# A change to a kernel

A Trainium2 kernel in raw Bass. Each change is traced through the code before it is run; then its result is given, and at the end why.

## The inputs

From the reference program:

~~~python
D_MODEL = 1024
BATCH = 1
SEQ = 256
DEPTH = 2
CHUNK = 64
HEAD_DIM = 64
N_HEADS_ATTN = 8
N_IDX_HEADS = 4
IDX_DIM = 64
TOPK_MAX = 256
Q_BLOCK = 64
N_HEADS_RET = 4
N_HEADS_MLSTM = 4
CONV_WIDTH = 4
ROPE_THETA = 10000.0
N_EXPERTS = 16
N_GROUPS = 4
EXPERTS_PER_GROUP = N_EXPERTS // N_GROUPS
TOP_K_EXPERTS = 2
D_FF_EXPERT = 256
LN_EPS = 1e-5
MIX_ATTN = N_HEADS_ATTN * HEAD_DIM
MIX_RET = N_HEADS_RET * HEAD_DIM
MIX_MLSTM = N_HEADS_MLSTM * HEAD_DIM
D_MIX = MIX_ATTN + MIX_RET + MIX_MLSTM
DEEPNORM_ALPHA = (2.0 * DEPTH) ** 0.25
DEEPNORM_BETA = (8.0 * DEPTH) ** -0.25
SPLIT_SIZES = (
    MIX_ATTN, MIX_ATTN, MIX_ATTN,
    N_IDX_HEADS * IDX_DIM, IDX_DIM, N_IDX_HEADS,
    MIX_RET, MIX_RET, MIX_RET, MIX_RET,
    MIX_MLSTM, MIX_MLSTM, MIX_MLSTM, MIX_MLSTM,
    N_HEADS_MLSTM, N_HEADS_MLSTM,
)
IN_PROJ_WIDTH = sum(SPLIT_SIZES)
SPLIT_OFFSETS = tuple(int(v) for v in np.cumsum((0,) + SPLIT_SIZES)[:-1])
SPLIT_POINTS = SPLIT_OFFSETS[1:]
BLOCK = 128
def setup_inputs(seed=0):
    out = dict(first_inputs(seed))
    for name, value in second_inputs(seed + 1).items():
        if name != "x":
            out[name + "_2"] = value
    return out
def setup_inputs(seed=0):
    import zlib
    import numpy as np
    out = dict(_drawn_inputs(seed))
    spreads = {}
    factors = {'i_bias': 64.0,
     'conv_b': 4.193,
     'lam_k1_2': 5.04,
     'lam_q2_2': 3.417,
     'lam_k2_2': 3.135,
     'gmlp_ln_b_2': 5.255,
     'swa_sinks_2': 4.212,
     'g_ple_gate_2': 4.403}
    for name, (base, spread) in spreads.items():
        noise = np.random.default_rng([zlib.crc32(name.encode()), seed]).standard_normal(out[name].shape)
        drawn = base * np.exp(spread * noise) if base else spread * noise
        out[name] = __import__('jax').numpy.asarray(drawn.astype(out[name].dtype))
    for name, factor in factors.items():
        out[name] = (out[name] * factor).astype(out[name].dtype)
    return out
~~~

## The kernel

This version passes the check below. Parts that the changes do not touch are left out, as marked.

~~~python
from contextlib import ExitStack
import concourse.bass as bass
from concourse import mybir
import numpy as np
F32 = mybir.dt.float32
F32R = mybir.dt.float32r
I32 = mybir.dt.int32
ALU = mybir.AluOpType
ACT = mybir.ActivationFunctionType
AX = mybir.AxisListType
P = 128
D = 1024
SEQ = 256
TT = SEQ // P
KT = D // P
DEPTH = 2
HD = 64
HALF = HD // 2
N = 512
# ... lines 20 to 25 left out
TWO_PI = 2.0 * np.pi
ROUND = 12582912.0
# ... lines 28 to 54 left out
GS = 4
# ... lines 56 to 59 left out
TABLES = 6
COLUMNS = 11
FIRST = [("a", l) for l in range(DEPTH)]
# ... lines 63 to 68 stand in the diff
WIN = [(t, g) for t in range(TT) for g in range(WG)]
PAIRS = [("diff", s) for s in range(len(DIFF))] + [("win", s) for s in range(len(WIN))]
PAIR_SLOTS = 3
FEATURE_STEPS = (3, 5, 7, 8)
DURING = (
    {1: ("ada", 10), 2: ("ada", 11), 4: ("next", 0), 5: ("next", 1), 6: ("next", 2), 7: ("next", 3), 9: ("next", 6),
     10: ("next", 7), 12: ("next", 8), 13: ("next", 9)},
    {1: ("ada", 10), 2: ("ada", 11)},
# ... lines 77 to 80 left out
def ring_order():
    order = []
    for l, s in enumerate(FIRST):
# ... lines 84 to 103 left out
B_ADA, LN_MIX_G, LN_MIX_B, LN_FFN_G, LN_FFN_B = 0, 96, 112, 128, 144
G_MIX, G_FFN, G_PLE, B_SP, CONV_W, CONV_B = 160, 176, 192, 208, 216, 248
CONST = {}
_at = 0
for _name, _w in (("ident", P), ("invf", HALF), ("first4", NG), ("first16", NE), ("shared", 0)):
    CONST[_name] = _at
    _at += _w
C_SHARED = _at
# ... lines 112 to 115 left out
def constants():
# ... lines 117 to 124 left out
    c1 = np.zeros((P, C1_W), np.float32)
# ... lines 126 to 131 left out
    c2 = np.zeros((P, C2_W), np.float32)
# ... lines 133 to 143 left out
class Done:
    def __init__(self, sem, known):
        self.sem, self.known, self.n, self.stage, self.marks = sem, known, 0, None, {}
    def begin(self, stage):
        self.stage = stage
        self.also("begin")
    def step(self, name=None, stage=None):
        self.n += 1
        if name is not None:
            self.also(name, stage)
        return 1
    def also(self, name, stage=None):
        stage = stage or self.stage
        assert (stage, name) not in self.marks, (stage, name)
        self.marks[stage, name] = self.n
    def of(self, stage, name):
        return self.known[stage, name] if self.known else 1
    def at(self, by, name):
        return self.of(by.stage, name)
    def now(self):
        return self.n
class Ring:
# ... lines 166 to 169 left out
        for c, (stage, name) in enumerate(order):
# ... lines 171 to 174 left out
    def sem(self, stage, name):
        return self.sems[self.slot(stage, name)]
    def level(self, stage, name):
        return self.count[stage, name]
# ... lines 179 to 181 left out
def program(nc, ins, out, known):
    ctx = ExitStack()
    with ctx:
        def sb(name, shape, dt=F32):
            return ctx.enter_context(nc.sbuf_tensor(name, shape, dt))
        def sb_parts(name, shape):
            with nc.sbuf_tensor(name, shape, F32) as whole:
                pass
            return whole, ctx.enter_context(nc.sbuf_tensor(f"{name}_parts", shape, F32R))
        def sem(name):
            return ctx.enter_context(nc.semaphore(name))
# ... lines 193 to 198 left out
        cshared = sb("cshared", [P, C_SHARED])
# ... lines 200 to 203 left out
        ones = sb("ones", [P, SEQ])
        pcol = sb("pcol", [P, 2 * P])
        cosf = sb("cosf", [P, TT, HD])
        sinf = sb("sinf", [P, TT, HD])
        cact = sb("cact", [P, KT])
# ... lines 209 to 215 left out
        prm = ex[:, 1, 0:2 * P].rearrange("p (a n) -> p a n", a=2)
        small = sb("small", [P, SMALL])
        tmp = sb("tmp", [P, 2, N])
        arena, arena_parts = sb_parts("arena", [P, ARENA])
        ident = cshared[:, 0:P]
# ... lines 221 to 224 left out
        def buf(*shape, of=arena):
            size = int(np.prod(shape))
            a = of[:, used[0]:used[0] + size]
            used[0] += size
            assert used[0] <= ARENA, used[0]
            if len(shape) == 2:
                a = a.rearrange("p (a b) -> p a b", a=shape[0])
            elif len(shape) == 3:
                a = a.rearrange("p (a b c) -> p a b c", a=shape[0], b=shape[1])
# ... lines 234 to 240 left out
        psum = ctx.enter_context(nc.psum_tensor("psum", [P, 8, N], F32))
        tensor_done, vector_done, scalar_done = sem("tensor_done"), sem("vector_done"), sem("scalar_done")
        g_landed = [sem(f"g_landed{i}") for i in range(GS)]
        d_landed = [sem(f"d_landed{i}") for i in range(DS)]
        start_loaded, x_loaded, tables_loaded = sem("start_loaded"), sem("x_loaded"), sem("tables_loaded")
# ... lines 246 to 251 stand in the diff
        V = Done(vector_done, known.get("V"))
        A = Done(scalar_done, known.get("A"))
        S = Done(None, known.get("S"))
        G = Ring(g_landed, GS, ring_order())
        DN = Ring(d_landed, DS, down_order())
        def gslot(stage, name):
            return gring[:, G.slot(stage, name)]
        def dslot(stage, name):
            return dring[:, DN.slot(stage, name)]
        def g_rest(stage, name):
            return gring_rest[:, G.slot(stage, name)]
# ... lines 263 to 286 left out
        bank_of, on_bank = {}, {}
        turn = [0]
        def take(name, reader, bank=None, pair=False):
            if bank is None:
                bank = turn[0] + (turn[0] % 2 if pair else 0)
                bank %= 6
                turn[0] = (bank + (2 if pair else 1)) % 6
            banks = (bank, bank + 1) if pair else (bank,)
            for done, stage, mark in dict.fromkeys(on_bank[b] for b in banks if b in on_bank):
                pe.wait_ge(done.sem, done.of(stage, mark))
            for b in banks:
                on_bank[b] = (reader, T.stage, ("read", name))
            bank_of[T.stage, name] = (bank, pair)
            return psum[:, bank:bank + 2, :] if pair else psum[:, bank, :]
        def bank(E, name):
            b, pair = bank_of[E.stage, name]
            return psum[:, b:b + 2, :] if pair else psum[:, b, :]
# ... lines 304 to 313 left out
        acc = tmp
# ... lines 315 to 362 left out
        posf = sc(TT)
# ... lines 364 to 369 left out
        posi = sb("posi", [P, TT], I32)
# ... lines 371 to 379 left out
        def transposed(tag, src, t, at, ready=None):
# ... lines 381 to 400 left out
        def token_product(ps, t, w, n, ks=range(KT)):
# ... lines 402 to 447 left out
        def pe_experts(ne, stage, sums=lambda e: None):
# ... lines 449 to 475 left out
            first = stage[0] == "a"
# ... lines 477 to 491 left out
            if first:
# ... lines 493 to 499 left out
        def pe_first(l):
            stage = FIRST[l]
            T.begin(stage)
            turn[0] = 0
            def mix_sum(c, place=None):
                ps = take(("sum", f"ada{c}"), V, place)
                pe.wait_ge(vector_done, V.at(T, ("acc", f"ada{c}")))
                s = (EARLY[l] + MIXING[l]).index(c) % 2
                if c in GATES:
                    last = nc.tensor.matmul(ps, ones[:, 0:P], acc[:, s, :], start=True, stop=True)
                else:
# ... lines 511 to 516 stand in the diff
                c = DURING[l][e - 1][1]
                order = sorted(DURING[l])
                i = order.index(e - 1)
                pe.wait_ge(vector_done, V.at(T, ("acc", during(l, e - 1))))
                pe.wait_ge(vector_done, V.at(T, ("hidT", e, 0)))
                pe.sem_inc(waited)
                if c in GATES:
                    last = nc.tensor.matmul(psum[:, 2, :], ones[:, 0:P], acc[:, i % 2, :], start=True, stop=True)
                else:
                    for j in range(N // P):
# ... lines 527 to 540 stand in the diff
                if name == "idx":
                    wait_features("hT", t)
                    pe.sem_inc(waited)
                ps = take((name, t), V if name in ("idx", "aq", "ak") else A)
                token_product(ps, t, gslot(stage, name), N_IDX if name == "idx" else N).then_inc(tensor_done, T.step((name, t)))
            def half_in_proj(name, t, q):
                if q == 0:
                    if t == 0:
                        pe.wait_ge(G.sem(stage, name), G.level(stage, name))
                    take((name, t), V if name == "rqk" else A, 5)
                last = token_product(bank(T, (name, t)), t, gslot(stage, name), N, range(4 * q, 4 * q + 4))
# ... lines 552 to 554 left out
            def transposed_rope(name, t, blocks, place=None):
                pe.wait_ge(vector_done, V.at(T, ("rope", name, t)))
                ps = take((name, "T", t), A, place)
                src = roped[:, rope_slot[name, t] % 3, :]
                for b in range(blocks):
                    last = nc.tensor.transpose(ps[:, b * P:(b + 1) * P], src[:, b * P:(b + 1) * P], ident)
                last.then_inc(tensor_done, T.step((name, "T", t)))
            def index_scores(t):
                nk = (t + 1) * P
                ps = take(("idxS", t), A, pair=True)
                if t == 0:
                    pe.sem_inc(waited)
# ... lines 567 to 573 left out
            def mqk(b):
                if b == 0:
                    pe.wait_ge(G.sem(stage, "mqk"), G.level(stage, "mqk"))
# ... lines 577 to 809 left out
        def pe_second(l):
# ... lines 811 to 958 left out
            pe.sem_inc(waited)
# ... lines 960 to 970 left out
            pe.wait_ge(DN.sem(stage, "up"), DN.level(stage, "up"))
            pe.wait_ge(scalar_done, A.at(T, "pT"))
            pe.sem_inc(waited)
# ... lines 974 to 988 left out
                            wait_weights(f"pg{h}", q)
                        last = half_tokens(ps, t, f"pg{h}", h_hi3, q)
                    last.then_inc(tensor_done, T.step(("pg", t, h)))
# ... lines 992 to 1004 stand in the diff
                pe_second(l)
        def ts(o, a, s1, s2, op0, op1=None):
            if op1 is None:
                return nc.vector.tensor_scalar(o, a, s1, None, op0)
            return nc.vector.tensor_scalar(o, a, s1, s2, op0, op1)
        def tt(o, a, b, op):
            return nc.vector.tensor_tensor(o, a, b, op)
        def stt(o, a, s, b, op0, op1):
            return nc.vector.scalar_tensor_tensor(o, a, s, b, op0, op1)
        def vmax(o, a):
            return nc.vector.tensor_reduce(o, a, AX.X, ALU.max)
        def vsum(o, a):
# ... lines 1017 to 1030 stand in the diff
            i = {0: 0, 1: 1, 3: 2, 4: 3}[c // 2]
            at = 4 * (c % 2)
            dve.wait_ge(tensor_done, T.at(V, ("sum", name)))
            tt(mod[i][:, at:at + 4], ps, pcol[:, B_ADA + 48 * l + 4 * c:B_ADA + 48 * l + 4 * c + 4], ALU.add).then_inc(vector_done, V.step(("read", ("sum", name))))
            dve.wait_ge(vector_done, V.now())
        def sum_gate(c, ps, name, number):
            dve.wait_ge(tensor_done, T.at(V, ("sum", name)))
            dve.wait_ge(gate_bias_loaded, 16 * number)
            dve.sem_inc(waited)
            g = gb[:, c % 2 * N:(c % 2 + 1) * N]
            stt(g, ps, 1.0, g, ALU.add, ALU.add).then_inc(vector_done, V.step(("read", ("sum", name))))
            dve.wait_ge(vector_done, V.now())
        def fold(which, g, b, m_scale, m_shift):
            scale, shift = folded[which]
            tt(scale, pcol[:, g:g + KT], m_scale, ALU.mult).then_inc(vector_done, V.step())
            tt(shift, pcol[:, b:b + KT], m_scale, ALU.mult).then_inc(vector_done, V.step())
# ... lines 1047 to 1049 left out
        def rope(ps, nh, t, o, name, last_read, space):
# ... lines 1051 to 1055 left out
            for h, g in ((0, 1), (1, 0)):
                sn = sinf[:, t, h * HALF:(h + 1) * HALF].unsqueeze(1).to_broadcast([P, nh, HALF])
                tt(b[:, :, h * HALF:(h + 1) * HALF], heads[:, :, g * HALF:(g + 1) * HALF], sn, ALU.mult).then_inc(vector_done, V.step(last_read if h else None))
# ... lines 1059 to 1061 left out
        def head_variance(name, hn, sq, hs, hv):
            vsum(hs, hn).then_inc(vector_done, V.step())
            dve.wait_ge(vector_done, V.now())
            ts(hs, hs, 1.0 / HD, None, ALU.mult).then_inc(vector_done, V.step())
# ... lines 1066 to 1124 left out
        def chunk_rest(stage, name, q, n=N):
            k = slice(4 * q, 4 * q + 4)
            dve.wait_ge(scalar_done, A.of(stage, ("hi", name, q)))
            tt(g_rest(stage, name)[:, k, 0:n], gslot(stage, name)[:, k, 0:n], rounded(stage, name, q)[:, :, 0:n], ALU.subtract).then_inc(vector_done, V.step(("lo", name, q), stage))
# ... lines 1129 to 1134 left out
        def dve_experts(ne, gated, following, read=lambda e: None, more=lambda e: None):
            def gated_hid(e, t):
                dve.wait_ge(scalar_done, A.at(V, ("silu", e, t)))
                up = psum[:, gu_bank(V.stage, e, t), FE:2 * FE]
                if gated:
                    stt(hid[:, t, :], up, gate[:, t * NE + e:t * NE + e + 1], sact[:, t, :], ALU.mult, ALU.mult).then_inc(vector_done, V.step(("hid", e, t)))
                else:
                    stt(hid[:, t, :], up, scale[:, t:t + 1], sact[:, t, :], ALU.mult, ALU.mult).then_inc(vector_done, V.step(("hid", e, t)))
# ... lines 1143 to 1145 left out
            def hid_rest(e, t):
                hi, lo = hid_T(V.stage, e, t)
                dve.wait_ge(scalar_done, A.at(V, ("hidT", e, t)))
                tt(lo.rearrange("p f n -> p (f n)"), psum[:, 2 + t, 0:FE],
# ... lines 1150 to 1160 left out
            if gated:
                gated_hid(ne - 1, 0)
                down_rest(ne - 1)
                hid_rest(ne - 1, 0)
# ... lines 1165 to 1170 stand in the diff
            in_turn = EARLY[l] + MIXING[l]
            in_experts = sorted(DURING[l])
# ... lines 1173 to 1184 stand in the diff
                columns_of(1)
                ada_of(3)
                columns_of(2)
# ... lines 1188 to 1193 stand in the diff
                    dve.wait_ge(tensor_done, T.of(FIRST[l - 1], (f"dn{t}", NE - 1)))
                    residual(psum[:, 4 + 2 * t, :], t, 0, ("read", ("out", t, 0)))
                    if t:
                        modulated("xT", "hT", 0, scale, shift)
                    residual(psum[:, 5 + 2 * t, :], t, 1, ("read", ("out", t, 1)))
# ... lines 1199 to 1208 left out
                    dve.wait_ge(tensor_done, T.at(V, (slots[i - 3][0], "T", slots[i - 3][1])))
# ... lines 1210 to 1218 left out
            def top_k(t):
# ... lines 1220 to 1222 left out
                for h in range(NI):
                    prev = cblock[:, C1["vis"] + t * SEQ:C1["vis"] + t * SEQ + nk] if h == 0 else w
                    stt(w, rel[:, (h % 2) * 2 + h // 2, 0:nk], iw_of[t][:, h:h + 1], prev, ALU.mult, ALU.add).then_inc(vector_done, V.step(("rel_read", t) if h == NI - 1 else None))
                    dve.wait_ge(vector_done, V.now())
                for r in range(TOPK // 8):
                    dve.sem_inc(waited)
                    nc.vector.max(top8, w).then_inc(vector_done, V.step())
                    dve.wait_ge(vector_done, V.now())
                    dve.sem_inc(waited)
# ... lines 1232 to 1271 left out
            def gate_rows():
                dve.wait_ge(tensor_done, T.at(V, "gatesT"))
                ps = bank(V, "gatesT")
                ts(g4[:, 0, :], ps[0:NR, 0:SEQ], ibias[0:NR, l:l + 1], None, ALU.add).then_inc(vector_done, V.step())
                dve.wait_ge(vector_done, V.now())
                ts(g4[:, 1, :], ps[0:NR, SEQ:2 * SEQ], fbias[0:NR, l:l + 1], None, ALU.add).then_inc(vector_done, V.step(("read", "gatesT")))
                dve.wait_ge(vector_done, V.now())
                stt(g4[:, 5, :], g4[:, 1, :], -1.0, g4[:, 1, :], ALU.mult, ALU.min).then_inc(vector_done, V.step("negabs"))
                dve.wait_ge(vector_done, V.now())
                ts(g4[:, 1, :], g4[:, 1, :], 0.0, None, ALU.min).then_inc(vector_done, V.step())
                dve.wait_ge(vector_done, V.now())
            def conv(b):
# ... lines 1284 to 1286 left out
                taps = [pcol[:, CONV_W + 16 * l + 4 * j + b:CONV_W + 16 * l + 4 * j + b + 1] for j in range(CONV)]
                ts(o, cin[:, b, 0:SEQ], taps[0], pcol[:, CONV_B + 4 * l + b:CONV_B + 4 * l + b + 1], ALU.mult, ALU.add).then_inc(vector_done, V.step())
                dve.wait_ge(vector_done, V.now())
                for j in range(1, CONV):
                    stt(o, cin[:, b, j:j + SEQ], taps[j], o, ALU.mult, ALU.add).then_inc(vector_done, V.step("conv" if b == 3 and j == CONV - 1 else None))
                    dve.wait_ge(vector_done, V.now())
            def gate_sums():
# ... lines 1294 to 1296 left out
                nc.vector.tensor_tensor_scan(g4[:, 1, :], ones[0:NR, 0:SEQ], g4[:, 4, :], 0.0, ALU.mult, ALU.add).then_inc(vector_done, V.step())
                dve.wait_ge(vector_done, V.now())
                tt(g4[:, 2, :], g4[:, 0, :], g4[:, 1, :], ALU.subtract).then_inc(vector_done, V.step())
                dve.wait_ge(vector_done, V.now())
                nc.vector.tensor_tensor_scan(g4[:, 3, :], g4[:, 2, :], g4[:, 2, :], 0.0, ALU.max, ALU.max).then_inc(vector_done, V.step())
                dve.wait_ge(vector_done, V.now())
# ... lines 1303 to 1308 stand in the diff
                rope_chunk("aq", t, NA)
            ada_of(4)
            dve.wait_ge(tables_loaded, 16 * TABLES)
# ... lines 1312 to 1319 left out
            for s in range(len(ATT)):
                if s + 2 < len(ATT):
                    att_in(s + 2)
                if s == 0:
                    sum_gate(4, bank(V, ("sum", "ada4")), "ada4", 2 * l + 1)
                    sum_gate(5, bank(V, ("sum", "ada5")), "ada5", 2 * l + 1)
# ... lines 1326 to 1328 left out
                if s in (1, 2) and l:
                    dve.wait_ge(rows_loaded, rows_count(FIRST[l - 1]))
# ... lines 1331 to 1542 left out
        def dve_second(l):
# ... lines 1544 to 1622 left out
            def pair_in(i):
                tag, s = PAIRS[i]
                t, g = (DIFF if tag == "diff" else WIN)[s]
                if i >= PAIR_SLOTS:
                    before, n = PAIRS[i - PAIR_SLOTS]
# ... lines 1628 to 1792 left out
            if following:
                V.stage = following
                modulated("xT", "hT", 0, pcol[:, G_MIX + KT * (l + 1):G_MIX + KT * (l + 2)])
# ... lines 1796 to 1803 left out
        def _(dve):
            V.begin("start")
            nc.vector.memset(ones[:, :], 1.0).then_inc(vector_done, V.step())
            nc.vector.memset(cin, 0.0).then_inc(vector_done, V.step())
# ... lines 1808 to 1857 stand in the diff
                dve_second(l)
        def activate(o, a, f, **k):
            return nc.scalar.activation(o, a, f, **k)
        def copy(o, a):
            return nc.scalar.activation(o, a, ACT.Copy)
        def rounded_weights(e, qs=range(2)):
            act.wait_ge(G.sem(A.stage, f"gu{e}"), G.level(A.stage, f"gu{e}"))
            w = gslot(A.stage, f"gu{e}")
# ... lines 1866 to 1868 left out
        def rounded_half(stage, name, q, n=N):
            act.wait_ge(G.sem(stage, name), G.level(stage, name))
            before, done, mark = rounded_before(stage, name, q)
            act.wait_ge(done.sem, done.of(before, mark))
            act.sem_inc(waited)
            copy(rounded(stage, name, q)[:, :, 0:n], gslot(stage, name)[:, 4 * q:4 * q + 4, 0:n]).then_inc(scalar_done, A.step(("hi", name, q), stage))
        def modulated_T(tag, name, t, scale, shift=None, hi=None):
# ... lines 1876 to 1878 left out
            for k in range(4, KT):
                o, a = hT[:, k, n], ps[:, (k - 4) * P:(k - 3) * P]
                if shift is None:
                    activate(o, a, ACT.Copy, scale=scale[:, k:k + 1]).then_inc(scalar_done, A.step((name, t, 1) if k == KT - 1 else None))
                else:
                    activate(o, a, ACT.Identity, scale=scale[:, k:k + 1], bias=shift[:, k:k + 1]).then_inc(scalar_done, A.step((name, t, 1) if k == KT - 1 else None))
# ... lines 1885 to 1893 left out
        def act_experts(ne, following, more=lambda e: None, scaled=lambda t: {}, between=lambda e: None):
            def silu(e, t):
                act.wait_ge(tensor_done, T.at(A, (f"gu{t}", e)))
                activate(sact[:, t, :], psum[:, gu_bank(A.stage, e, t), 0:FE], ACT.Silu, **scaled(t)).then_inc(scalar_done, A.step(("silu", e, t)))
            def down_rounded(e):
                act.wait_ge(DN.sem(A.stage, f"dn{e}"), DN.level(A.stage, f"dn{e}"))
                copy(d_hi[e % 2], dslot(A.stage, f"dn{e}")).then_inc(scalar_done, A.step(("d_hi", e)))
            def hid_rounded(e, t):
                act.wait_ge(tensor_done, T.at(A, ("tr", e, t)))
                copy(hid_T(A.stage, e, t)[0].rearrange("p f n -> p (f n)"), psum[:, 2 + t, 0:FE]).then_inc(scalar_done, A.step(("hidT", e, t)))
            first = A.stage[0] == "a"
# ... lines 1905 to 1914 left out
            if first:
# ... lines 1916 to 1921 left out
        def root_of(name, var, *t):
            act.wait_ge(vector_done, V.at(A, (name, "var", *t)))
            activate(var, var, ACT.Sqrt).then_inc(scalar_done, A.step((name, "sqrt", *t)))
            act.wait_ge(scalar_done, A.now())
# ... lines 1926 to 1935 stand in the diff
                    modulated_T("xT", "hT", t, *folded["mix"])
            def row_T(name, dst, blocks, t):
                act.wait_ge(tensor_done, T.at(A, (name, "T", t)))
# ... lines 1939 to 1946 left out
            def relu(t):
# ... lines 1948 to 1952 left out
                for h in range(2):
                    activate(rel[:, 2 * h:2 * h + 2, 0:nk], ps[:, h, :].rearrange("p (i k) -> p i k", i=2)[:, :, 0:nk], ACT.Relu).then_inc(scalar_done, A.step(("rel", t) if h else None))
# ... lines 1955 to 2065 left out
        def sum_squares(name, t, src, junk=junk):
# ... lines 2067 to 2081 left out
        def act_second(l):
# ... lines 2083 to 2136 left out
            def quarter(name, n):
                q, j = divmod(n, 2)
                act.wait_ge(G.sem(stage, name), G.level(stage, name))
                before, done, mark = rounded_before(stage, name, q)
# ... lines 2141 to 2144 left out
            def pair_T(i):
                tag, s = PAIRS[i]
                act.wait_ge(tensor_done, T.at(A, (tag, "PT", s)))
                if i >= 2:
                    before, n = PAIRS[i - 2]
# ... lines 2150 to 2239 left out
            def gated(t, h):
                act.wait_ge(tensor_done, T.at(A, ("pg", t, h)))
                if h == 0:
                    act.wait_ge(vector_done, V.at(A, ("scale", "ple", t)))
                    act.sem_inc(waited)
                activate(y2[:, t, h * N:(h + 1) * N], bank(A, ("pg", t, h)), ACT.Sigmoid, **scaled(t)).then_inc(scalar_done, A.step(("sig", t, h)))
                A.also(("read", ("pg", t, h)))
            def squares(t, h):
                act.wait_ge(vector_done, V.at(A, ("eg", t, h)))
                activate(junk[:, h * N:(h + 1) * N], y2[:, t, h * N:(h + 1) * N], ACT.Square, accum_out=agg[:, 2 * t + h:2 * t + h + 1]).then_inc(scalar_done, A.step((("post", "ple"), "ss", t) if h else None))
# ... lines 2250 to 2255 left out
            if following:
                A.stage = following
                act.wait_ge(vector_done, V.of(stage, ("x", "ple", 0)))
# ... lines 2259 to 2263 left out
            if following:
                A.stage = following
                modulated_T("xT", "hT", 0, pcol[:, G_MIX + KT * (l + 1):G_MIX + KT * (l + 2)], hi=h_hi[1])
# ... lines 2267 to 2270 left out
            if following:
                A.stage = following
                act.wait_ge(vector_done, V.of(stage, ("x", "ple", 1)))
                sum_squares(("pre", "mix"), 1, x)
# ... lines 2275 to 2289 stand in the diff
                act_second(l)
        def load(dst, src, s):
            nc.sync.dma_start(dst, src).then_inc(s, 16)
# ... lines 2293 to 2298 stand in the diff
                return T, (name[:2], 1, int(name[2:]))
            return T, (name, 1)
        def free_slot(stage, name):
            if G.earlier(stage, name) is not None:
                before, used = G.earlier(stage, name)
                done, mark = last_use(before, used)
                sp.wait_ge(done.sem, done.of(before, mark))
                sp.sem_inc(waited)
        def load_ada(stage, name):
            kind, c = ("ada", int(name[3:])) if name.startswith("ada") else ("next", int(name[4:]))
            w = layer("w_ada", FIRST.index(stage) + (kind == "next"))
            free_slot(stage, name)
            load(gslot(stage, name)[:, :, 0:N], by_row(w[:, c * N:(c + 1) * N]), G.sem(stage, name))
        def load_gate_bias(l, c):
            load(gb[:, :], ins["b_ada"][l:l + 1, c * N:(c + 2) * N].rearrange("a n -> (a n)").partition_broadcast(P), gate_bias_loaded)
        def load_halves(stage, name, gate_w, up_w):
            free_slot(stage, name)
            load(gslot(stage, name)[:, :, 0:FE], gate_w, G.sem(stage, name))
            load(gslot(stage, name)[:, :, FE:2 * FE], up_w, G.sem(stage, name))
        def load_down(stage, name, src):
            if DN.earlier(stage, name) is not None:
                before, used = DN.earlier(stage, name)
                if stage[0] == "b" and name in ("dn0", "dn1"):
                    sp.wait_ge(tensor_done, T.at(S, ("wo", 1, 0)))
                else:
                    sp.wait_ge(tensor_done, T.of(before, ("dn1", int(used[2:]))))
                sp.sem_inc(waited)
            load(dslot(stage, name), src, DN.sem(stage, name))
        def load_first(stage):
            wi = layer("w_in_2", SECOND.index(stage))
            free_slot(stage, "avcv")
            for a, c0, n in ((0, 768, 384), (384, IN2 - P, P)):
                load(gslot(stage, "avcv")[:, :, a:a + n], by_row(wi[:, c0:c0 + n]), G.sem(stage, "avcv"))
        def sp_first(l):
# ... lines 2333 to 2345 left out
            for name in names[:names.index("gu0")]:
                if name in CHUNKS1:
                    free_slot(stage, name)
                    c0, c1 = CHUNKS1[name]
# ... lines 2350 to 2391 left out
        def sp_second(l):
# ... lines 2393 to 2403 left out
            if l == 0:
                sp.wait_ge(vector_done, V.of(FIRST[-1], ("o_cat", "ret")))
                load(cblock[:, 0:C2_W], ins["c_second"], const_loaded)
                sp.wait_ge(tensor_done, T.of(FIRST[-1], ("gu1", NE - 2)))
            else:
                sp.wait_ge(tensor_done, T.of(SECOND[l - 1], ("pg", 1, 1)))
            sp.sem_inc(waited)
# ... lines 2411 to 2422 left out
            else:
                sp.wait_ge(vector_done, V.of(SECOND[l - 1], ("x", "ple", 1)))
# ... lines 2425 to 2428 left out
            for h in range(2):
                free_slot(stage, f"wo{h}")
                load(gslot(stage, f"wo{h}")[:, :, 0:N], by_row(wo[:, h * N:(h + 1) * N]), G.sem(stage, f"wo{h}"))
# ... lines 2432 to 2437 left out
            for h in range(2):
                free_slot(stage, f"pg{h}")
                load(gslot(stage, f"pg{h}")[:, :, 0:N], by_row(wg[:, h * N:(h + 1) * N]), G.sem(stage, f"pg{h}"))
            load_down(stage, f"dn{NF - 1}", by_row(wd[(NF - 1) * FE:NF * FE, :]))
            sp.wait_ge(vector_done, V.at(S, ("x", "mix", 1)))
            load(rows[:, 0, :], layer("g_ple_post_2", l).partition_broadcast(P), rows_loaded)
            load_down(stage, "up", by_row(layer("w_ple_up_2", l)))
        @block.sync
        def _(sp):
# ... lines 2447 to 2468 stand in the diff
                sp_second(l)
            for t in range(TT):
                sp.wait_ge(vector_done, V.of(SECOND[-1], ("x", "ple", t)))
# ... lines 2472 to 2474 left out
_INS = ["x", "c", "positions", "w_ada", "b_ada", "w_in", "i_bias", "f_bias", "conv_w", "conv_b", "w_out", "ln_mix_g",
        "ln_mix_b", "w_router", "b_router", "w_gate", "w_up", "w_down", "ln_ffn_g", "ln_ffn_b", "p_2", "g_pre_mix_2",
        "w_in_2", "lam_q1_2", "lam_k1_2", "lam_q2_2", "lam_k2_2", "g_diff_sub_2", "gmlp_ln_g_2", "gmlp_ln_b_2",
        "w_spatial_2", "b_spatial_2", "swa_sinks_2", "w_out_2", "g_post_mix_2", "g_pre_ffn_2", "w_ffn_in_2",
        "w_ffn_out_2", "g_post_ffn_2", "w_ple_up_2", "w_ple_gate_2", "g_ple_gate_2", "g_ple_post_2"]
def kernel(**inputs):
    import concourse.bacc as _bacc
    from concourse.bass_utils import run_bass_kernel_spmd as _run
    arrays = {f"in_{n}": np.ascontiguousarray(inputs[n]) for n in _INS}
    arrays |= {f"in_{n}": a for n, a in constants().items()}
    def build(known):
        nc = _bacc.Bacc("TRN2", target_bir_lowering=False, num_devices=1)
        ins = {n[3:]: nc.dram_tensor(n, a.shape, mybir.dt.from_np(a.dtype), kind="ExternalInput").ap()
# ... lines 2488 to 2494 left out
~~~

## The check

Each version is built for the chip and then run in the instruction-level simulator with its race detector on. The run must end, and the outputs must be finite and agree with the reference within bounds. A version can fail by a data race, a semaphore race, a deadlock, NaN or inf, wrong values, a read of memory that it has not written, or a refusal by the build. The simulator fills memory that was never written with NaN and refuses most reads of bytes that still belong to an earlier tile. The race detector takes semaphore waits and drains, with what follows from them, as order. Queue order serves between TensorE's matmuls and transposes, except in the row-tile case below; on another engine it does not order a compute instruction's write after an earlier compute instruction's read, whatever the distance. It also counts as data races, when nothing orders them, two engines on one PSUM bank and 32-partition quadrant, reads included; two matmuls from different row tiles of one tiling mode into one bank and quadrant; and two Pool instructions in which different Q7 cores both read or both write the same 16 partitions, the cores being counted from each operand's start partition. A wait on an engine's compute instruction covers its earlier compute instructions. Most reads of SBUF or PSUM bytes last written under another tensor's name are refused, padding included.

## Change 1, to the kernel above

~~~diff
--- before.py
+++ after.py
@@ -63,6 +63,7 @@
 SECOND = [("b", l) for l in range(DEPTH)]
 GATES = (4, 5, 10, 11)
 EARLY = ((0, 1, 2, 3), ())
+EARLY_K = KT // 2
 MIXING = ((4, 5, 6, 7, 8, 9), (4, 5))
 IN_DOWN = ("avcv", "aq", "ak", "buv", "cqk", "wo0")
 DIFF = [(t, h) for t in range(TT) for h in range(DH)]
@@ -246,6 +247,7 @@
         columns_loaded, params_loaded = sem("columns_loaded"), sem("params_loaded")
         gate_bias_loaded = sem("gate_bias_loaded")
         gains_loaded, rows_loaded = sem("gains_loaded"), sem("rows_loaded")
+        positions_loaded = sem("positions_loaded")
         const_loaded, stored, waited = sem("const_loaded"), sem("stored"), sem("waited")
         known = known or {}
         T = Done(tensor_done, known.get("T"))
@@ -511,6 +513,25 @@
                     for j in range(N // P):
                         last = nc.tensor.matmul(ps[:, j:j + 1], acc[:, s, j * P:(j + 1) * P], ones[:, 0:1], start=True, stop=True)
                 last.then_inc(tensor_done, T.step(("sum", f"ada{c}")))
+            def early_product(c):
+                ps = take(("sum", f"ada{c}"), V)
+                pe.wait_ge(G.sem(stage, f"ada{c}"), G.level(stage, f"ada{c}"))
+                w = gslot(stage, f"ada{c}")
+                for j in range(N // P):
+                    for k in range(EARLY_K):
+                        nc.tensor.matmul(ps[:, j:j + 1], w[:, k, j * P:(j + 1) * P], cact[:, k:k + 1], start=(j, k) == (0, 0), stop=False)
+            def early_sum(c):
+                ps = bank(T, ("sum", f"ada{c}"))
+                pe.wait_ge(vector_done, V.at(T, ("acc", f"ada{c}")))
+                for j in range(N // P):
+                    last = nc.tensor.matmul(ps[:, j:j + 1], acc[:, c % 2, j * P:(j + 1) * P], ones[:, 0:1], start=False, stop=j == N // P - 1)
+                last.then_inc(tensor_done, T.step(("sum", f"ada{c}")))
+            def columns():
+                pe.wait_ge(columns_loaded, 16 * COLUMNS)
+                ps = take("columns", V, 7)
+                for n in range(2):
+                    last = nc.tensor.transpose(ps[:, n * P:(n + 1) * P], prm[:, n, :], ident)
+                last.then_inc(tensor_done, T.step("columns"))
             def expert_sum(e):
                 if e - 1 not in DURING[l]:
                     return
@@ -527,14 +548,23 @@
                         last = nc.tensor.matmul(psum[:, 2, j:j + 1], acc[:, i % 2, j * P:(j + 1) * P], ones[:, 0:1], start=True, stop=True)
                 last.then_inc(tensor_done, T.step(("sum", during(l, e - 1))))
             if l == 0:
-                mix_sum(0)
-                mix_sum(1)
+                pe.wait_ge(vector_done, V.of("start", "cact"))
+                turn[0] = 1
+                early_product(0)
+                columns()
+                early_sum(0)
+                early_product(1)
+                early_sum(1)
                 pe.wait_ge(x_loaded, 16)
+                pe.sem_inc(waited)
             transposed("xT", x, 0, 4, ("xn", "in", 0) if l else None)
             if l == 0:
+                early_product(2)
+                early_sum(2)
+                early_product(3)
+                early_sum(3)
                 transposed("xT", x, 1, 6)
-                mix_sum(2)
-                mix_sum(3)
+                turn[0] = 0
             def in_proj(name, t):
                 if t == 0:
                     pe.wait_ge(G.sem(stage, name), G.level(stage, name))
@@ -992,13 +1022,9 @@
         @block.tensor
         def _(pe):
             T.begin("start")
-            pe.wait_ge(start_loaded, 16 * 3)
+            pe.wait_ge(start_loaded, 16 * 2)
             nc.tensor.transpose(psum[:, 0, 0:KT], c8, ident[0:KT, 0:KT]).then_inc(tensor_done, T.step("c"))
-            pe.wait_ge(columns_loaded, 16 * COLUMNS)
-            for n in range(2):
-                last = nc.tensor.transpose(psum[:, 1, n * P:(n + 1) * P], prm[:, n, :], ident)
-            last.then_inc(tensor_done, T.step("columns"))
-            on_bank[0], on_bank[1] = (V, "start", "cact"), (V, "start", "columns")
+            on_bank[0] = (V, "start", "cact")
             for l in range(DEPTH):
                 pe_first(l)
             for l in range(DEPTH):
@@ -1017,14 +1043,14 @@
             return nc.vector.tensor_reduce(o, a, AX.X, ALU.add)
         def over(col, *shape):
             return col.unsqueeze(2).to_broadcast([P, *shape])
-        def ada(stage, name, s, before):
+        def ada(stage, name, s, before, first=0):
             dve.wait_ge(G.sem(stage, name), G.level(stage, name))
             if before is not None:
                 dve.wait_ge(tensor_done, T.at(V, ("sum", before)))
             w, a = gslot(stage, name), acc[:, s, :]
-            ts(a, w[:, 0, 0:N], cact[:, 0:1], None, ALU.mult).then_inc(vector_done, V.step())
-            dve.wait_ge(vector_done, V.now())
-            for k in range(1, KT):
+            ts(a, w[:, first, 0:N], cact[:, first:first + 1], None, ALU.mult).then_inc(vector_done, V.step())
+            dve.wait_ge(vector_done, V.now())
+            for k in range(first + 1, KT):
                 stt(a, w[:, k, 0:N], cact[:, k:k + 1], a, ALU.mult, ALU.add).then_inc(vector_done, V.step(("acc", name) if k == KT - 1 else None))
                 dve.wait_ge(vector_done, V.now())
         def sum_columns(l, c, ps, name):
@@ -1165,6 +1191,51 @@
                 more(ne - 1)
                 gated_hid(ne - 1, 1)
                 hid_rest(ne - 1, 1)
+        def parameter_columns():
+            dve.wait_ge(tensor_done, T.at(V, "columns"))
+            nc.vector.tensor_copy(pcol[:, :], bank(V, "columns")[:, 0:2 * P]).then_inc(vector_done, V.step(("read", "columns")))
+            dve.wait_ge(vector_done, V.now())
+            bcol = pcol[:, B_ADA:B_ADA + 48 * DEPTH].rearrange("p (l c) -> p l c", l=DEPTH)
+            for c in (8, 32):
+                ts(bcol[:, :, c:c + 8], bcol[:, :, c:c + 8], 1.0, None, ALU.add).then_inc(vector_done, V.step())
+            dve.wait_ge(vector_done, V.now())
+        def rotation(t):
+            if t == 0:
+                dve.wait_ge(positions_loaded, 16)
+                nc.vector.tensor_copy(posf, posi[:, :]).then_inc(vector_done, V.step())
+                dve.wait_ge(vector_done, V.now())
+            invf = cshared[:, CONST["invf"]:CONST["invf"] + HALF]
+            c1 = 6.28125
+            c2 = float(np.float32(np.float16(TWO_PI - c1)))
+            c3 = TWO_PI - c1 - c2
+            ang, k, r = ones[:, P:P + HALF], ones[:, P + HALF:P + 2 * HALF], ones[:, P + 2 * HALF:P + 3 * HALF]
+            ts(ang, invf, posf[:, t:t + 1], None, ALU.mult).then_inc(vector_done, V.step())
+            dve.wait_ge(vector_done, V.now())
+            for cos in (0, 1):
+                ts(k, ang, 1.0 / TWO_PI, 0.25 * cos, ALU.mult, ALU.add).then_inc(vector_done, V.step())
+                dve.wait_ge(vector_done, V.now())
+                ts(k, k, ROUND, None, ALU.add).then_inc(vector_done, V.step())
+                dve.wait_ge(vector_done, V.now())
+                ts(k, k, -ROUND, None, ALU.add).then_inc(vector_done, V.step())
+                dve.wait_ge(vector_done, V.now())
+                stt(r, k, -c1, ang, ALU.mult, ALU.add).then_inc(vector_done, V.step())
+                dve.wait_ge(vector_done, V.now())
+                for c in (c2, c3):
+                    stt(r, k, -c, r, ALU.mult, ALU.add).then_inc(vector_done, V.step())
+                    dve.wait_ge(vector_done, V.now())
+                ts(r, r, np.pi / 2 * cos, None, ALU.add).then_inc(vector_done, V.step())
+                dve.wait_ge(vector_done, V.now())
+                o = (cosf if cos else sinf)[:, t, HALF:HD]
+                ts(o, r, -3.141592, 3.141592, ALU.max, ALU.min).then_inc(vector_done, V.step(("angle", t, cos)))
+                dve.wait_ge(vector_done, V.now())
+            if t == TT - 1:
+                nc.vector.memset(ones[:, P:SEQ], 1.0).then_inc(vector_done, V.step("ones"))
+                dve.wait_ge(vector_done, V.now())
+        def rotation_tables(t):
+            dve.wait_ge(scalar_done, A.at(V, ("trig", t)))
+            nc.vector.tensor_copy(cosf[:, t, 0:HALF], cosf[:, t, HALF:HD]).then_inc(vector_done, V.step())
+            ts(sinf[:, t, 0:HALF], sinf[:, t, HALF:HD], -1.0, None, ALU.mult).then_inc(vector_done, V.step())
+            dve.wait_ge(vector_done, V.now())
         def dve_first(l):
             stage = FIRST[l]
             V.begin(stage)
@@ -1173,12 +1244,14 @@
             def ada_of(c):
                 if c in in_turn:
                     i = in_turn.index(c)
-                    ada(stage, f"ada{c}", i % 2, f"ada{in_turn[i - 2]}" if i >= 2 else None)
+                    ada(stage, f"ada{c}", i % 2, f"ada{in_turn[i - 2]}" if i >= 2 else None, EARLY_K if c in EARLY[l] else 0)
             def columns_of(c):
                 if c in in_turn:
                     sum_columns(l, c, bank(V, ("sum", f"ada{c}"))[:, 0:4], f"ada{c}")
             if l == 0:
                 ada_of(0)
+                parameter_columns()
+                rotation(0)
                 ada_of(1)
                 ada_of(2)
                 columns_of(0)
@@ -1188,6 +1261,7 @@
                 columns_of(3)
                 for t in range(TT):
                     modulated("xT", "hT", t, mod[1], mod[0])
+                rotation(1)
             else:
                 scale, shift = folded["mix"]
                 for t in range(TT):
@@ -1303,6 +1377,8 @@
                 tt(g4[:, 4, :], g4[:, 1, :], g4[:, 3, :], ALU.add).then_inc(vector_done, V.step("bm"))
                 dve.wait_ge(vector_done, V.now())
             for t in range(TT):
+                if l == 0:
+                    rotation_tables(t)
                 rope_chunk("idx", t, NI + 1)
                 scale_iw(t)
             for t in range(TT):
@@ -1808,50 +1884,9 @@
             nc.vector.memset(mv, 1.0).then_inc(vector_done, V.step())
             nc.vector.memset(wr[:, KT * NE:], 0.0).then_inc(vector_done, V.step("wr_pad"))
             dve.wait_ge(vector_done, V.now())
-            dve.wait_ge(start_loaded, 16 * 3)
             dve.wait_ge(scalar_done, A.at(V, "sigc"))
             tt(cact[:, :], cact[:, :], psum[:, 0, 0:KT], ALU.mult).then_inc(vector_done, V.step("cact"))
             dve.wait_ge(vector_done, V.now())
-            dve.wait_ge(tensor_done, T.at(V, "columns"))
-            nc.vector.tensor_copy(pcol[:, :], psum[:, 1, 0:2 * P]).then_inc(vector_done, V.step("columns"))
-            dve.wait_ge(vector_done, V.now())
-            bcol = pcol[:, B_ADA:B_ADA + 48 * DEPTH].rearrange("p (l c) -> p l c", l=DEPTH)
-            for c in (8, 32):
-                ts(bcol[:, :, c:c + 8], bcol[:, :, c:c + 8], 1.0, None, ALU.add).then_inc(vector_done, V.step())
-            dve.wait_ge(vector_done, V.now())
-            nc.vector.tensor_copy(posf, posi[:, :]).then_inc(vector_done, V.step())
-            dve.wait_ge(vector_done, V.now())
-            invf = cshared[:, CONST["invf"]:CONST["invf"] + HALF]
-            c1 = 6.28125
-            c2 = float(np.float32(np.float16(TWO_PI - c1)))
-            c3 = TWO_PI - c1 - c2
-            for t in range(TT):
-                ang, k, r = tmp[:, 0, 0:HALF], tmp[:, 0, HALF:HD], tmp[:, 1, 0:HALF]
-                ts(ang, invf, posf[:, t:t + 1], None, ALU.mult).then_inc(vector_done, V.step())
-                dve.wait_ge(vector_done, V.now())
-                for cos in (0, 1):
-                    ts(k, ang, 1.0 / TWO_PI, 0.25 * cos, ALU.mult, ALU.add).then_inc(vector_done, V.step())
-                    dve.wait_ge(vector_done, V.now())
-                    ts(k, k, ROUND, None, ALU.add).then_inc(vector_done, V.step())
-                    dve.wait_ge(vector_done, V.now())
-                    ts(k, k, -ROUND, None, ALU.add).then_inc(vector_done, V.step())
-                    dve.wait_ge(vector_done, V.now())
-                    stt(r, k, -c1, ang, ALU.mult, ALU.add).then_inc(vector_done, V.step())
-                    dve.wait_ge(vector_done, V.now())
-                    for c in (c2, c3):
-                        stt(r, k, -c, r, ALU.mult, ALU.add).then_inc(vector_done, V.step())
-                        dve.wait_ge(vector_done, V.now())
-                    ts(r, r, np.pi / 2 * cos, None, ALU.add).then_inc(vector_done, V.step())
-                    dve.wait_ge(vector_done, V.now())
-                    o = (cosf if cos else sinf)[:, t, HALF:HD]
-                    ts(o, r, -3.141592, 3.141592, ALU.max, ALU.min).then_inc(vector_done, V.step(("angle", t, cos)))
-                    dve.wait_ge(vector_done, V.now())
-            dve.wait_ge(scalar_done, A.at(V, "trig"))
-            for t in range(TT):
-                nc.vector.tensor_copy(cosf[:, t, 0:HALF], cosf[:, t, HALF:HD]).then_inc(vector_done, V.step())
-                dve.wait_ge(vector_done, V.now())
-                ts(sinf[:, t, 0:HALF], sinf[:, t, HALF:HD], -1.0, None, ALU.mult).then_inc(vector_done, V.step(("rope_tables") if t else None))
-                dve.wait_ge(vector_done, V.now())
             for l in range(DEPTH):
                 dve_first(l)
             for l in range(DEPTH):
@@ -1926,10 +1961,17 @@
         def act_first(l):
             stage = FIRST[l]
             A.begin(stage)
+            def sines(t):
+                for cos in (0, 1):
+                    o = (cosf if cos else sinf)[:, t, HALF:HD]
+                    act.wait_ge(vector_done, V.at(A, ("angle", t, cos)))
+                    activate(o, o, ACT.Sin).then_inc(scalar_done, A.step(("trig", t) if cos else None))
             if l == 0:
+                sines(0)
                 act.wait_ge(vector_done, V.at(A, ("read", ("sum", "ada3"))))
                 for t in range(TT):
                     modulated_T("xT", "hT", t, mod[1], mod[0])
+                sines(1)
             else:
                 for t in range(TT):
                     root_of("in", rstd[:, t:t + 1], t)
@@ -2275,15 +2317,25 @@
         @block.scalar
         def _(a):
             A.begin("start")
+            with nc.allow_non_contiguous_dma("one position per partition"):
+                nc.scalar.dma_start(posi[:, :], ins["positions"].rearrange("a (t p) -> p (a t)", p=P)).then_inc(positions_loaded, 16)
+            def in_rows(c, name, spec, **k):
+                src = ins[name].rearrange(spec, **k)
+                nc.scalar.dma_start(prm[c % P:c % P + src.shape[0], c // P, :], src).then_inc(columns_loaded, 16)
+            in_rows(B_ADA, "b_ada", "l (k p) -> (l k) p", p=P)
             act.wait_ge(tensor_done, T.at(A, "c"))
             activate(cact[:, :], psum[:, 0, 0:KT], ACT.Sigmoid).then_inc(scalar_done, A.step("sigc"))
             act.wait_ge(scalar_done, A.now())
-            for t in range(TT):
-                for cos in (0, 1):
-                    o = (cosf if cos else sinf)[:, t, HALF:HD]
-                    act.wait_ge(vector_done, V.at(A, ("angle", t, cos)))
-                    activate(o, o, ACT.Sin).then_inc(scalar_done, A.step("trig" if (t, cos) == (TT - 1, 1) else None))
-                    act.wait_ge(scalar_done, A.now())
+            in_rows(LN_MIX_G, "ln_mix_g", "l (k p) -> (l k) p", p=P)
+            in_rows(LN_MIX_B, "ln_mix_b", "l (k p) -> (l k) p", p=P)
+            in_rows(LN_FFN_G, "ln_ffn_g", "l (k p) -> (l k) p", p=P)
+            in_rows(LN_FFN_B, "ln_ffn_b", "l (k p) -> (l k) p", p=P)
+            in_rows(G_MIX, "g_pre_mix_2", "l (k p) -> (l k) p", p=P)
+            in_rows(G_FFN, "g_pre_ffn_2", "l (k p) -> (l k) p", p=P)
+            in_rows(G_PLE, "g_ple_gate_2", "l (k p) -> (l k) p", p=P)
+            in_rows(B_SP, "b_spatial_2", "l g p -> (l g) p")
+            in_rows(CONV_W, "conv_w", "l j (b p) -> (l j b) p", p=P)
+            in_rows(CONV_B, "conv_b", "l (b p) -> (l b) p", p=P)
             for l in range(DEPTH):
                 act_first(l)
             for l in range(DEPTH):
@@ -2293,6 +2345,8 @@
         def last_use(stage, name):
             if name.startswith("gu"):
                 return T, ("gu1", int(name[2:]))
+            if stage == FIRST[0] and name in [f"ada{c}" for c in EARLY[0]]:
+                return T, ("sum", name)
             if name.startswith("ada") or name.startswith("next"):
                 return V, ("acc", name)
             if name.startswith("wo") or name.startswith("pg"):
@@ -2447,22 +2501,6 @@
             S.begin("start")
             load(c8, ins["c"].rearrange("a (k p) -> (a k) p", p=P), start_loaded)
             load(cshared[:, :], ins["c_shared"], start_loaded)
-            with nc.allow_non_contiguous_dma("one position per partition"):
-                load(posi[:, :], ins["positions"].rearrange("a (t p) -> p (a t)", p=P), start_loaded)
-            def in_rows(c, name, spec, **k):
-                src = ins[name].rearrange(spec, **k)
-                load(prm[c % P:c % P + src.shape[0], c // P, :], src, columns_loaded)
-            in_rows(B_ADA, "b_ada", "l (k p) -> (l k) p", p=P)
-            in_rows(LN_MIX_G, "ln_mix_g", "l (k p) -> (l k) p", p=P)
-            in_rows(LN_MIX_B, "ln_mix_b", "l (k p) -> (l k) p", p=P)
-            in_rows(LN_FFN_G, "ln_ffn_g", "l (k p) -> (l k) p", p=P)
-            in_rows(LN_FFN_B, "ln_ffn_b", "l (k p) -> (l k) p", p=P)
-            in_rows(G_MIX, "g_pre_mix_2", "l (k p) -> (l k) p", p=P)
-            in_rows(G_FFN, "g_pre_ffn_2", "l (k p) -> (l k) p", p=P)
-            in_rows(G_PLE, "g_ple_gate_2", "l (k p) -> (l k) p", p=P)
-            in_rows(B_SP, "b_spatial_2", "l g p -> (l g) p")
-            in_rows(CONV_W, "conv_w", "l j (b p) -> (l j b) p", p=P)
-            in_rows(CONV_B, "conv_b", "l (b p) -> (l b) p", p=P)
             for l in range(DEPTH):
                 sp_first(l)
             for l in range(DEPTH):
~~~

### Trace

1. The diff in order.
   - `EARLY_K = KT // 2`, which is 4. New semaphore `positions_loaded`.
   - `pe_first`: `early_product`, `early_sum` and `columns` are added. The l == 0 prologue sets `turn[0] = 1`, uses pool banks for ada0 to ada3 and bank 7 for `columns`, then sets `turn[0] = 0`.
   - Tensor start: `start_loaded` wait lowered to 32; transposes into bank 1 removed; `on_bank[1]` entry removed.
   - `ada(..., first)`: the Vector sum begins at k = 4 for early chunks.
   - `parameter_columns`, `rotation(t)` and `rotation_tables(t)` are moved into `dve_first`; scratch moves from `tmp` to `ones[:, P:P + 96]`.
   - `act_first`: `sines(t)`; the scalar start now issues the `posi` and `prm` DMAs.
   - `last_use` for early ada slots becomes the tensor sum; the sync loads of `posi` and `prm` are removed.

2. Accumulation in `early_product`. `start=(j, k) == (0, 0)` sets start once, at j = 0, k = 0. That clears the bits of the whole bank in all four quadrants, since M = 128. Column 0 then adds for k = 1 to 3. At j = 1, k = 0 column 1's bit is clear, so it overwrites, then adds; j = 3 likewise. `early_sum` adds `acc` times ones into columns 0 to 3 with `start=False`, and the bits are set. The Trainium skill's PSUM page gives exactly this idiom: start only on the first matmul of the bank, disjoint columns after it. Is another start issued into that bank between product and sum? For ada0 `columns()` runs between, in bank 7. The sums therefore hold k = 0 to 3 from the array and 4 to 7 from `acc`.

3. Shapes and operands. `w[:, k, j*P:(j+1)*P]` is 128 by 128 in SBUF, `cact[:, k:k + 1]` is 128 by 1, and the output is `ps[:, j:j+1]`, four bytes wide in PSUM. Both operands are F32. `cact` is ordered by `pe.wait_ge(vector_done, V.of("start", "cact"))`, and `w` by the ring's level wait. `acc[:, c % 2, :]` agrees with `i % 2` in `ada_of`, as `EARLY[0]` is (0, 1, 2, 3).

4. Slot reuse of the gring. Tensor now reads early chunks as well as Vector. Could the next load overwrite k = 0 to 3 too soon? `return T, ("sum", name)` covers the products issued earlier on tensor, and that sum itself waits for Vector's `("acc", name)`, so both readers are covered.

5. Bank choice for the four products, by hand. With `bank is None`, `bank = turn[0] % 6` and `turn[0] = (bank + 1) % 6`.
   - `turn[0] = 1`.
   - `early_product(0)`: bank 1, turn 2.
   - `columns()`: explicit bank 7, turn unchanged.
   - `early_product(1)`: bank 2, turn 3.
   - `transposed("xT", x, 0, 4, ...)`: placed at 4.
   - `early_product(2)`: bank 3, turn 4.
   - `early_product(3)`: bank 4, turn 5.
   
   The replaced code began with `turn[0] = 0` and `mix_sum` took banks 0, 1, 2, 3. The new start at 1 moves ada3 to bank 4.

6. Is bank 4 still occupied by xT for t = 0? The body of `transposed` is left out. Its arguments are 4 for t = 0 and 6 for t = 1; a transposed token block is 8 × 128 = 1024 fp32 columns, or two banks, so t = 0 fills 4 and 5 and t = 1 fills 6 and 7. `modulated_T` indexes its second half as `ps[:, (k - 4) * P:...]`, which fits one bank per half. Bank 4 is thus live from the transpose until its reader has taken it into `hT`.

7. Who reads it, and when? Vector: `columns_of(3)` and only then `modulated("xT", "hT", t, mod[1], mod[0])`. Scalar: `act.wait_ge(vector_done, V.at(A, ("read", ("sum", "ada3"))))` and only then `modulated_T`. Both readers come after the read of the ada3 sum. The reason is data: `mod[1]` holds the scale columns made from chunks 2 and 3.

8. What does `take` do for ada3 on bank 4? It runs `for done, stage, mark in dict.fromkeys(on_bank[b] ...): pe.wait_ge(done.sem, done.of(stage, mark))`. If `transposed` enters its bank through `take`, the mark is the read of xT's first half at t = 0.
   - Tensor stops in `early_product(3)` until that read.
   - Vector's read stands behind `columns_of(3)`, whose `sum_columns` does `dve.wait_ge(tensor_done, T.at(V, ("sum", name)))`.
   - `("sum", "ada3")` is incremented in `early_sum(3)`, after the stopped instruction.
   
   Tensor waits for Vector and Vector for tensor. If the mark belongs to scalar, that engine waits for the ada3 read on Vector and the loop closes through it. Nothing else increments these counts.

9. The alternative: `transposed` writes the bank without registering it. Then the start matmul overwrites column 0, and j = 1 to 3 columns 1 to 3, of the unread xT, and the values are wrong. Some other users of places visible in print, such as `transposed_rope` with `take((name, "T", t), A, place)`, register through `take`, and `bank_of` is what their readers look up. The registering reading is the more likely one.

10. Bank 7. `columns` registers `("read", "columns")` on Vector; `parameter_columns` runs after `ada_of(0)`, which needs only its load and `cact`. The t = 1 transpose into 6 and 7 can proceed past that.

11. Moved setup. `posi` is awaited by `positions_loaded` at 16, and 11 `prm` DMAs make 16 × 11 on `columns_loaded`. Removing Vector's `start_loaded` wait leaves `invf` ordered through `sigc`, then tensor's transpose of c, then its wait at 32 for both remaining loads. `posi` and `prm` being loaded from the scalar queue is HWDGE, which the Trainium skill's DMA page allows.

12. Rotation scratch occupies columns 128 to 223 of `ones`; the tensor reads in the early part use column 0 only, and the memset back to 1.0 follows `rotation(1)`, before the scans on the same engine. Each step waits on `V.now()`. `rotation_tables` waits for `("trig", t)`. No loop arises: `sines(0)` needs only angles, which Vector makes before ada1.

13. Weighing. The accumulation, the slot reuse and the setup moves hold. The bank walk 1, 2, 3, 4 puts ada3 on the bank of an xT block whose readers need ada3. That is fixed by program order and independent of timing, so the forecast is a circular wait between tensor and Vector in the first layer. Wrong values follow only if the unseen transpose helper skips the bank record.

Verdict before the run: it deadlocks (chance of passing: 5 in 100).

### Result

The version deadlocked.

~~~text
DeadlockException: Deadlock detected!
simulate(): machine quiescent with 6 timeline(s) still parked — deadlock:
  Core 0: DVE waits for PE, PE waits for DVE.
  Core 0: DVE is stuck at I-7911 (TensorTensor, kernel.py:1037): tensor_done (Sem100) is 7 and must be >= 8. PE I-156 (Matmult, kernel.py:527) would add 1, but comes 20 instructions after I-135, where PE is stuck; 730 more instructions would add to it.
  Core 0: PE is stuck at I-135 (EventSemaphore, just before kernel.py:522): vector_done (Sem101) is 45 and must be >= 50. DVE I-7911 (TensorTensor, kernel.py:1037) would add 1, but DVE is stuck at it; 1556 more instructions would add to it.
  Core 0: PL is stuck at I-14004 (EventSemaphore): barrier_Pool_Activation_PE_DVE_SP_gather (Sem96) is 0 and must be >= 4. ACT I-13995 (Drain, just after kernel.py:1895) would add 1, but comes 1239 instructions after I-11329, where ACT is stuck; 3 more instructions would add to it.
  Core 0: SP is stuck at I-13369 (EventSemaphore, just before kernel.py:2344): tensor_done (Sem100) is 7 and must be >= 8. PE I-156 (Matmult, kernel.py:527) would add 1, but comes 20 instructions after I-135, where PE is stuck; 730 more instructions would add to it.
  Core 0: ACT is stuck at I-11329 (EventSemaphore, just before kernel.py:1895): vector_done (Sem101) is 45 and must be >= 46. DVE I-7911 (TensorTensor, kernel.py:1037) would add 1, but DVE is stuck at it; 1556 more instructions would add to it.
~~~

## Trying a fix

Step 8 found it: `tensor_done` 7 lacks the ada3 sum (8); PE's 50 is likely xT's first-half read, behind DVE's ada3 read (46). `turn[0] = 1` caused the overlap. Starting at 0 uses free bank 0 and keeps ada3 on bank 3.

~~~diff
--- before.py
+++ after.py
@@ -550,5 +550,5 @@
             if l == 0:
                 pe.wait_ge(vector_done, V.of("start", "cact"))
-                turn[0] = 1
+                turn[0] = 0
                 early_product(0)
                 columns()
~~~

The walk becomes 0, 1, 2, 3, so no early product meets xT on banks 4 and 5. Bank 0's last reader is `cact`, which PE has already awaited, and its sum is cleared by its own start. Later products still begin at 0 and then wait only for the ada0 read, already needed by the first modulation. The remaining risk is a second fault behind the deadlock, in the moved rotation, `ones` scratch or left-out users of the shifted banks; a pass is likely. Chance of passing: 82 in 100.

The patched version passed the check.

The run confirms that banks 0 to 3 break the cycle; the patched version was not run on a chip. It cures the fault and gives up no part of the change. The forecast's "wait only for the ada0 read" holds for bank 0 alone: `take` makes each later product wait for its own bank's last reader. That xT reaches bank 5 rests on the left-out `transposed`.

## Why change 1 failed

The rule that decides is `take`'s: a bank may be retaken only after its registered reader, and here that reader needs `mod`, made from the sum about to be computed. Before the change the counter began at 0, so the four chunks stayed on banks 0 to 3, below xT's places. A chip would hang on the same unsatisfiable waits, which the Trainium skill's page on debugging hangs names as a cause; not run there.

The trace in hindsight. The forecast was right. Step 5, the bank walk 1, 2, 3, 4, with step 8 decided it. Steps 6, 8 and 9 rested on the left-out body of `transposed`: that the block fills banks 4 and 5, that it registers its bank, and which engine holds the mark. The result settles registration and the engine: PE waits on `vector_done`, so the mark is Vector's, not scalar's. That closes step 9's alternative of an unregistered bank giving wrong values. `tensor_done` at 7 also confirms that the ada2 sum completed, so the stop is in `early_product(3)`. The trace named no second fault, and the run of the patched version showed none.

To carry over. When a change moves the start of a rotating bank counter or interleaves its users with blocks at fixed banks, walk the counter to its last use and check whether it lands on a live bank whose reader waits, directly or through other engines, for the value now being produced or for anything the waiting engine issues after it.
